# A change to a kernel

A Trainium2 kernel in raw Bass. Each change is traced through the code before it is run; then its result is given, and at the end why.

## The inputs

From the reference program:

~~~python
D_MODEL = 1024
BATCH = 1
SEQ = 256
DEPTH = 1
DEC_BATCH = 8
DEC_SEQ = 1
PAST_LEN = 2048
PAGE_SIZE = 128
MLA_HEADS = 8
Q_LORA = 256
KV_LORA = 128
QK_NOPE = 128
QK_ROPE = 64
V_HEAD = 128
ROPE_THETA = 10000.0
ATTN_SCALE = (QK_NOPE + QK_ROPE) ** -0.5
Q_BLOCK = 128
GLA_HEADS = 4
GLA_DK = 128
GLA_DV = 256
GLA_RANK = 16
GLA_TAU = 16.0
GLA_CHUNK = 64
N_MEM = 256
MEM_HEADS = 4
MEM_HEAD_DIM = 128
N_EXPERTS = 32
TOP_K = 4
D_FF = 1024
SWIGLU_LIMIT = 7.0
SWIGLU_ALPHA = 1.702
EPS = 1e-6
MLA_V_WIDTH = MLA_HEADS * V_HEAD
GLA_K_WIDTH = GLA_HEADS * GLA_DK
GLA_V_WIDTH = GLA_HEADS * GLA_DV
MEM_WIDTH = MEM_HEADS * MEM_HEAD_DIM
IN_SPLITS = (Q_LORA, KV_LORA, QK_ROPE, GLA_K_WIDTH, GLA_K_WIDTH, GLA_V_WIDTH, GLA_V_WIDTH, GLA_RANK, D_MODEL, D_MODEL)
D_IN = Q_LORA + KV_LORA + QK_ROPE + 2 * GLA_K_WIDTH + 2 * GLA_V_WIDTH + GLA_RANK + 2 * D_MODEL
kernel_name = "hybrid_mla_gla_moe_decode_step"
~~~

The reference program's inputs, by name, type and shape:

~~~text
x_prompt: float32 [1, 256, 1024]
x_sample: float32 [8, 1, 1024]
cache_kv_latent: float32 [1, 160, 128, 128]
cache_k_rope: float32 [1, 160, 128, 64]
state_gla: float32 [1, 8, 4, 128, 256]
cache_mem_k: float32 [1, 8, 256, 4, 128]
cache_mem_v: float32 [1, 8, 256, 4, 128]
page_table: int32 [8, 16]
mem_prompt: float32 [1, 256, 1024]
g_attn: float32 [1, 1024]
w_in: float32 [1, 1024, 5584]
g_q: float32 [1, 256]
g_kv: float32 [1, 128]
w_uq: float32 [1, 256, 1536]
w_uk: float32 [1, 128, 8, 128]
w_uv: float32 [1, 128, 8, 128]
w_a2: float32 [1, 16, 512]
b_a: float32 [1, 512]
g_gla: float32 [1, 256]
w_o_mla: float32 [1, 1024, 1024]
w_o_gla: float32 [1, 1024, 1024]
w_out: float32 [1, 1024, 1024]
g_mem: float32 [1, 1024]
w_mk: float32 [1, 1024, 512]
w_mv: float32 [1, 1024, 512]
g_cross: float32 [1, 1024]
w_mq: float32 [1, 1024, 512]
w_mo: float32 [1, 512, 1024]
g_ffn: float32 [1, 1024]
w_router: float32 [1, 1024, 32]
b_router: float32 [1, 32]
w_gate_up: float32 [1, 32, 1024, 2048]
b_gate_up: float32 [1, 32, 2048]
w_down: float32 [1, 32, 1024, 1024]
b_down: float32 [1, 32, 1024]
g_final: float32 [1024]
~~~

## The kernel

This version passes the check below. Parts that the changes do not touch are left out, as marked.

~~~python
from contextlib import ExitStack
import numpy as np
import concourse.bass as bass
from concourse import mybir
ALU = mybir.AluOpType
ACT = mybir.ActivationFunctionType
F32 = mybir.dt.float32
I32 = mybir.dt.int32
U32 = mybir.dt.uint32
AX = mybir.AxisListType.X
P = 128
D = 1024
KC = D // P
PROMPT, SAMPLE = 256, 8
T = PROMPT + SAMPLE
TILES = [(0, 128), (128, 128), (256, 8)]
H_MLA, NOPE, ROPE, LORA = 8, 128, 64, 128
H_GLA, DK, DV, CH = 4, 128, 256, 64
NCH = PROMPT // CH
H_MEM, NMEM = 4, 256
NE, TOPK, DFF = 32, 4, 1024
CAP = 64
SEATS = CAP - SAMPLE
MAX_PASS = -(-PROMPT // SEATS)
# ... lines 25 to 34 left out
GAINS = {"g_attn": 0, "g_mem": 8, "g_cross": 16, "g_ffn": 24, "g_final": 32, "g_q": 40, "g_kv": 42, "g_gla": 43, "b_a": 45}
# ... lines 36 to 41 left out
N_CONST = sum(n for _, n in CONSTS.values())
KEPT = CONSTS["before"][0] + CONSTS["before"][1]
A_NORMED, A_TABLE = 19840, 19840 + KC * T
A_SMALL = A_TABLE + N_CONST - KEPT
MOE_END = 13352
ARENA = MOE_END + 3 * SLOT
assert A_SMALL + 896 + 1024 <= ARENA
def constants():
# ... lines 50 to 78 left out
    pick = np.zeros((8, 8, 32), f)
    for b in range(8):
        pick[b, b] = 1
    put("pick", pick.reshape(8, 256))
# ... lines 83 to 89 stand in the diff
       + ["ga"] + EARLY[0:2] + [f"la{h}" for h in range(4)]
       + [n for h in range(8) for n in EARLY[2 + 2 * h:4 + 2 * h] + AT_UNIT.get(h, []) + [f"att{h}"]]
# ... lines 92 to 101 left out
TURN = (["gains0", "gains1", "uk0", "uk1"] + [f"m{c}" for c in range(8)]
# ... lines 103 to 107 left out
TI = {n: i for i, n in enumerate(TURN)}
# ... lines 109 to 120 left out
def build(nc, ins, outs, consts, gains):
# ... lines 122 to 126 left out
    with ctx:
        sems = {}
        def S(name):
            if name not in sems:
                sems[name] = ctx.enter_context(nc.semaphore("s_" + name))
            return sems[name]
        def sb(name, n, dt=F32, p=P):
            return ctx.enter_context(nc.sbuf_tensor(name, [p, n], dt))
        B = [ctx.enter_context(nc.psum_tensor(f"bank{i}", [P, 512], F32)) for i in range(8)]
# ... lines 136 to 142 left out
        A = sb("arena", ARENA)
        normed = A[:, A_NORMED:A_NORMED + KC * T]
        table = A[:, A_TABLE:A_TABLE + N_CONST - KEPT]
        whole = sb("npass", 4, I32)
# ... lines 147 to 149 left out
        ident, ones = con("ident"), con("ones")
        def slot(n):
            if n < RING_SLOTS:
                return ring[:, n * SLOT:(n + 1) * SLOT]
            o = {6: MOE_END, 7: 0, 8: MOE_END + SLOT, 9: MOE_END + 2 * SLOT}[n]
            return A[:, o:o + SLOT]
        def view(o, n, b=None):
            v = A[:, o:o + n]
            return v if b is None else v.rearrange("p (a b) -> p a b", b=b)
        X = ring[:, 4 * SLOT:6 * SLOT]
# ... lines 160 to 162 left out
        h_T = resid[:].rearrange("p (c t) -> p c t", t=T)
        n_T = normed.rearrange("p (c t) -> p c t", t=T)
# ... lines 165 to 170 stand in the diff
            v = view(o[0], n, b)
            o[0] += n
# ... lines 173 to 188 left out
        own_lat, own_rope = (view(18480 + 256 * i, 256).rearrange("p (b k) -> p b k", k=32) for i in range(2))
# ... lines 190 to 206 left out
        def turned(eng, name):
            eng.wait_ge(turn_sem(name), TI[name] // 2 + 1)
        def lin_done(eng, name):
            eng.wait_ge(S("product_out"), LI[name] + 1)
# ... lines 211 to 217 left out
        def w_ready(eng, name):
            n = RI[name]
            eng.wait_ge(S(f"slot{RING_SLOT[n]}_loaded"), 16 * (len(before_in_slot(n)) + 1))
        x_tok = xview(0, 3072, D)
# ... lines 222 to 225 left out
        X_BANK = [B[i] for i in (0, 1, 2, 3, 7, 4, 5, 6)]
        row_sums = view(14806, 5)
        square_junk = [view(a, 1024) for a in (8384, 9408, 16432, 17456, 11520)]
        lat = [xview(1024 * i, 1024, 128) for i in range(4)]
# ... lines 230 to 236 left out
        gqT, gkT = view(15408, 1056, T), view(15408 + 1056, 1056, T)
        gla, gb = view(2048, 1056, T), view(2048 + 1056, 1056, T)
        gvT = big5
        q_pairs, q_turned = view(6272, 4 * T, T), view(11552, 4 * T, T)
        ge, gtmp = view(17520, 1056, T), xview(4096, 1056, T)
        states = view(2048, 4096).rearrange("p (h c v) -> p h c v", h=H_GLA, c=NCH)
        q_wide = view(18816, 1024).rearrange("p (h b k) -> p h b k", h=H_GLA, k=32)
        o_smp = xview(5152, 256)
        st_buf = [view(2048 + 1024 * i, 1024, DV) for i in range(4)]
# ... lines 246 to 259 stand in the diff
                return [(v_tok[:, c, 512 * g:512 * g + 512], P, (0, 512))]
            return [(vs_tok[32 * g:32 * g + SAMPLE, :], SAMPLE, (0, 512))]
        o_tok = view(12608, 2048, D)
# ... lines 263 to 275 left out
        xshift, xsum, xinv = (view(2560 + 16 * i, 10) for i in range(3))
# ... lines 277 to 289 left out
        wselT = moe_buf(T)
# ... lines 291 to 297 left out
        y_rows = moe_buf(1024)
# ... lines 299 to 312 left out
        def hn_part(i):
            tt, g = ROWS[i]
            n = TILES[tt][1]
            src = row_bank(i)[0:n, :].rearrange("t (p k) -> t k p", k=KC)
# ... lines 317 to 320 left out
        def _(sp):
# ... lines 322 to 328 left out
            for half in range(2):
                for name, w, at in (("gv", w_in, C_GV), ("gg", w_in, C_GG), ("zm", w_in, C_ZM), ("zg", w_in, C_ZG),
                                    ("om", w_o_mla, 0), ("og", w_o_gla, 0), ("wo", w_out, 0)):
# ... lines 332 to 343 stand in the diff
                sp.dma_start(into(RING_SLOT[n], nk, cols), src).then_inc(S(f"slot{RING_SLOT[n]}_loaded"), 16)
                if name == "in_a":
                    sp.dma_start(m_tok, mem_prompt[0].rearrange("(t p) d -> p t d", p=P)).then_inc(S("mem_loaded"), 16)
                    sp.dma_start(table, consts[:, KEPT:]).then_inc(S("const_loaded"), 16)
                    sp.dma_start(wuk, w_uk[0].rearrange("r h n -> r (h n)")).then_inc(S("uk_loaded"), 16)
            def load_expert(n, rows, used=None):
                if used is not None:
                    sp.wait_ge(S(f"slot{n}_used"), used)
                sp.dma_start(slot(n).rearrange("p (c n) -> p c n", n=rows.shape[-1]), rows).then_inc(S(f"slot{n}_loaded"), 16)
            def gate_up_of(e, j):
                if isinstance(e, int):
                    return w_gate_up[0, e].rearrange("(p c) n -> p c n", p=P)[:, 2 * j:2 * j + 2, :]
                return w_gate_up[0, bass.ds(e, 1)].rearrange("o (p c) n -> p (o c) n", p=P)[:, 2 * j:2 * j + 2, :]
# ... lines 357 to 366 left out
            def loads_of_pass(p):
# ... lines 368 to 390 left out
                for i, n in enumerate(LAST_DOWN_SLOT):
                    sp.wait_ge(S(f"slot{n}_used"), p * (NE // 2 + 1) + NE // 2)
                    sp.dma_start(slot(n)[:, 0:2 * D].rearrange("p (c n) -> p c n", n=D), down_of(NE - 1, i // 2)[:, 2 * (i % 2):2 * (i % 2) + 2, :])\
                        .then_inc(S(f"slot{n}_loaded"), 16)
# ... lines 395 to 397 left out
            lin_full(sp, last_reader[1])
            load_expert(1, gate_up_of(0, 1))
            lin_full(sp, last_reader[2])
            load_expert(2, gate_up_of(0, 2))
            lin_full(sp, "xs")
            load_expert(6, gate_up_of(0, 3))
# ... lines 404 to 414 stand in the diff
                load_expert(DOWN_SLOT[h], down_of(0, h))
            loads_of_pass(0)
            sp.wait_ge(S("npass"), 1)
            npass = sp.value_load(whole[0:1, 0:1], min_val=1, max_val=MAX_PASS)
            with sp.If(npass > 1):
# ... lines 420 to 424 left out
            sp.wait_ge(S(f"slot{DOWN_SLOT[0]}_used"), npass * N_DOWN)
            r = GAINS["g_final"]
            sp.dma_start(g_rows, gains[r:r + KC, :].rearrange("(o c) p -> o (c p)", o=1).to_broadcast([P, D])).then_inc(S("g_rows"), 16)
            for tt, (t0, n) in enumerate(TILES):
                dst = y_prompt[0, t0:t0 + n, :] if tt < 2 else y_sample[:, 0, :]
                sp.wait_ge(S("y_rows_out"), tt + 1)
                if tt == 2:
                    sp.wait_ge(S("rstd"), 10)
                sp.dma_start(dst, y_tok[0:n, tt, :]).then_inc(S("y_stored"), 16)
            sp.wait_ge(S("y_stored"), 48)
        @block.gpsimd
        def _(pool):
            pool.dma_start(pages[0:16, 0:8].bitcast(I32), page_table.rearrange("b j -> j b"), allow_slow_non_contiguous=True)\
                .then_inc(S("pages_loaded"), 16)
            pool.wait_ge(S("x_loaded"), 48)
# ... lines 440 to 442 left out
            pool.dma_start(b_r[:], b_router.to_broadcast([P, NE])).then_inc(S("small_loaded"), 16)
# ... lines 444 to 450 stand in the diff
                off = bass.IndirectOffsetOnAxis(ap=idx[:, n // 4 % 2, 4 * (n // 8) + j:4 * (n // 8) + j + 1], axis=0)
                pool.indirect_dma_start(lat[j].rearrange("p a b -> p (a b)"), None, lat_rows, off).then_inc(S(f"lat{j}"), 16)
# ... lines 453 to 455 left out
            pool.wait_ge(S("turn_full"), TI["m7"] + 1)
            for n in range(16):
# ... lines 458 to 460 left out
                if n == 7:
                    turned(pool, "ckvt")
                    turned(pool, "krt")
                    for tt, (t0, m) in enumerate(TILES):
                        dl = o_lat_p[0, 0, t0:t0 + m, :] if tt < 2 else o_lat_s[0, :, 0, :]
                        dr = o_rope_p[0, 0, t0:t0 + m, :] if tt < 2 else o_rope_s[0, :, 0, :]
                        pool.dma_start(dl, ckv_tok[0:m, tt, :]).then_inc(S("stored"), 16)
                        pool.dma_start(dr, kr_tok[0:m, tt, :]).then_inc(S("stored"), 16)
            for n in range(16):
# ... lines 470 to 474 left out
                if n == 3:
                    for tt in range(2):
                        turned(pool, f"mkt{tt}")
                        pool.dma_start(o_memk_p[0, 0, tt * P:(tt + 1) * P].rearrange("p h d -> p (h d)"), mk_tok[tt]).then_inc(S("mem_k_stored"), 16)
# ... lines 479 to 493 stand in the diff
            pool.dma_start(o_state_p[0, 0].rearrange("h k v -> k h v"), states[:, :, NCH - 1, :]).then_inc(S("state_p_out"), 16)
# ... lines 495 to 498 left out
            pool.wait_ge(S("turn_full"), TI["xk7_0"] + 1)
# ... lines 500 to 502 left out
            pool.wait_ge(S("y_rows"), 4)
            pool.dma_start(y_rows[0:32, :], b_down[0]).then_inc(S("b_down"), 16)
            for j in range(4):
                pool.dma_start(b_gu[32 * j:32 * j + 32, :], b_gate_up[0, :, 512 * j:512 * j + 512]).then_inc(S("b_gate_up"), 16)
            pool.wait_ge(S("stored"), 16 * 7)
# ... lines 508 to 510 left out
        def _(pe):
# ... lines 512 to 522 left out
            def turn(name, parts):
                assert TURN[order[1]] == name, name
                order[1] += 1
                i = TI[name]
                if i >= 2:
                    pe.wait_ge(turn_sem(name), i // 2)
                for at, src in parts:
                    k, m = src.shape[0], src.shape[-1]
                    r = src.base_partition()
                    mm = nc.tensor.transpose(turn_bank(name)[0:m, at:at + k], src, ident[r:r + k, r:r + k])
                mm.then_inc(S("turn_full"), 1)
            def norm(k, src, nchunk, width, groups=1):
                pe.wait_ge(S("squares"), squares_before(k) + 1)
                for g in range(groups):
                    for c in range(nchunk):
                        mm = nc.tensor.matmul(B[4 + g][:, 0:width], ones, src[:, (g * nchunk + c) * width:(g * nchunk + c + 1) * width],
                                              start=(c == 0), stop=(c == nchunk - 1))
                mm.then_inc(S("square_sums"), 1)
            def norm_chunk(k, c, width=T):
                pe.wait_ge(S("squares"), squares_before(k) + c + 1)
                mm = nc.tensor.matmul(B[4][:, 0:width], ones, squares[:, c * width:(c + 1) * width], start=(c == 0), stop=(c == KC - 1))
                if c == KC - 1:
                    mm.then_inc(S("square_sums"), 1)
            def w(name, nk, cols):
                return slot(RING_SLOT[RI[name]])[:, 0:nk * cols].rearrange("p (c n) -> p c n", c=nk)
            def project(names, ring_name, nk, cols, rhs, width=T, m=P, first=0):
                w_ready(pe, ring_name)
                for j, name in enumerate(names):
                    a = first + m * j
                    open_bank(name)
                    for k in range(nk):
# ... lines 554 to 563 stand in the diff
                    turned(pe, f"gains{c - 6}")
                for tt, (t0, n) in enumerate(TILES):
                    mm = nc.tensor.transpose(X_BANK[c][:, t0:t0 + n], x_tok[0:n, tt, c * P:(c + 1) * P], ident[0:n, 0:n])
# ... lines 567 to 585 left out
            mm.then_inc(S("square_sums"), 1)
# ... lines 587 to 648 left out
            def past_scores(g):
                pe.wait_ge(S("keys_turned"), 8 * g + 8)
                for c in range(6):
                    for j in range(4):
                        for a in range(4):
                            rows = slice(32 * a, 32 * a + 32)
# ... lines 655 to 687 left out
            for h in range(H_GLA):
                lin(f"la{h}", [(w_a2_sb[:, 128 * h:128 * h + 128], ga)], T)
            def turn_at_unit(u):
                if u in (1, 2):
# ... lines 692 to 707 stand in the diff
            def pair_scores(k):
                if k == 0:
# ... lines 710 to 716 left out
                for qb, cols in QUERY_BLOCKS:
                    for odd in range(2):
                        half = slice(ROPE * odd, ROPE * odd + ROPE)
# ... lines 720 to 733 left out
            def past_values(i):
# ... lines 735 to 737 left out
                for j in range(4):
                    pe.wait_ge(S(f"lat{j}"), 16 * (5 + i))
# ... lines 740 to 749 left out
            for u in range(8):
# ... lines 751 to 763 left out
                        values_up(int(name[2]))
# ... lines 765 to 784 stand in the diff
                mm.then_inc(S("state_read"), 1)
            def chunk_scores(tt):
                pe.wait_ge(S("gla_qk"), 1)
                open_bank(f"A{tt}")
                for h in range(H_GLA):
                    for odd in range(2):
                        t0 = P * tt + CH * odd
                        mm = nc.tensor.matmul(lin_bank(f"A{tt}")[CH * odd:CH * odd + CH, CH * h:CH * h + CH], gkT[:, h, t0:t0 + CH],
                                              gqT[:, h, t0:t0 + CH], start=True, stop=True)
# ... lines 794 to 806 stand in the diff
                turn(f"ko{tt}", [(128 * h, gtmp[:, h, P * tt:P * tt + P]) for h in range(H_GLA)])
            turned(pe, "ko0")
            turned(pe, "ko1")
            for h in range(H_GLA):
# ... lines 811 to 814 left out
                for tt in range(2):
                    for odd in range(2):
                        rows = slice(CH * odd, CH * odd + CH)
# ... lines 818 to 830 left out
            for tt in range(2):
                for pair in range(2):
                    name = f"go{2 * tt + pair}"
                    open_bank(name)
                    for h in (2 * pair, 2 * pair + 1):
                        at = DV * (h % 2)
                        for odd in range(2):
                            rows = slice(CH * odd, CH * odd + CH)
                            mm = nc.tensor.matmul(lin_bank(name)[rows, at:at + DV], AT[rows, tt, h, :], v_tok[rows, tt, DV * h:DV * h + DV],
                                                  start=True, stop=(tt + odd == 0))
                        for odd in range(2):
                            c = 2 * tt + odd
                            rows = slice(CH * odd, CH * odd + CH)
# ... lines 844 to 868 left out
            for h in range(4):
                open_bank(f"mq{h}")
                for k in range(KC):
                    if h == 0:
                        pe.wait_ge(S("gained"), k + 1)
                    mm = nc.tensor.matmul(lin_bank(f"mq{h}")[:, 0:T], w("mq", 8, 512)[:, k, P * h:P * h + P], n_T[:, k, :],
# ... lines 875 to 881 stand in the diff
                for qb in range(2):
# ... lines 883 to 950 left out
            def turn_row_tile(i):
                tt, g = ROWS[i]
                t0, n = TILES[tt]
# ... lines 954 to 958 left out
            def keep_clock(n):
                for _ in range(n):
                    nc.tensor.transpose(B[3][:, 0:P], ident, ident)
# ... lines 962 to 964 left out
                mm = nc.tensor.matmul(lin_bank("lg")[NE * (k % 4):NE * (k % 4) + NE, 0:T], w_r[:, NE * k:NE * k + NE], n_T[:, k, :], start=(k < 4), stop=(k >= 4))
# ... lines 966 to 972 stand in the diff
            for tt, (t0, n) in enumerate(TILES):
                lin(f"lt{tt}", [(rstd2[:, 0, t0:t0 + n], eyes[:, 0:NE])], NE, n)
            turned(pe, "xp2")
            turned(pe, "xp3")
# ... lines 977 to 982 left out
            nc.tensor.matmul(ranks[:, 0:2 * NE], con("before"), take_wide[:, NE:3 * NE], start=False, stop=False)
            nc.tensor.matmul(ranks[:, 2 * NE:3 * NE], ones, take[:, 0, :], start=False, stop=True).then_inc(S("product_full"), 1)
# ... lines 985 to 1126 left out
            def rows_of_residual(tt):
                t0, n = TILES[tt]
# ... lines 1129 to 1132 left out
            def add_to_rows(done):
                for tt, (t0, n) in enumerate(TILES):
                    for g in range(2):
                        mm = nc.tensor.matmul(Y_BANK[tt][g][0:n, :], wselT[:, t0:t0 + n], y_rows[:, 512 * g:512 * g + 512], start=False, stop=True)
                        if done:
                            mm.then_inc(S(done), 1)
            def experts(p):
                expert_pair(0, p, True)
                with pe.Fori(1, NE // 2 - 1) as q:
                    expert_pair(q, p, False)
# ... lines 1143 to 1148 stand in the diff
                    pe.wait_ge(S("weights_copied"), p * (NE // 2) + 1)
                    add_to_rows(None)
                    pe.wait_ge(S("selected"), p * (NE // 2) + 1)
                    pe.wait_ge(S("x_pair"), p * NE)
# ... lines 1153 to 1161 stand in the diff
            order = [0]
            steps = [0]
            def link(ins):
                steps[0] += 1
                ins.then_inc(S("act_step"), 1)
                act.wait_ge(S("act_step"), steps[0])
            def out(name, dst, func=ACT.Copy, m=P, width=T, src=None, **kw):
# ... lines 1169 to 1171 left out
                nc.scalar.activation(dst, lin_bank(name)[0:m, 0:width] if src is None else src, func, **kw).then_inc(S("product_out"), 1)
            def gain(c, n, name):
                act.wait_ge(S("resid_added"), KC * n + c + 1)
                nc.scalar.activation(n_T[:, c, :], h_T[:, c, :], ACT.Copy, scale=gT[:, GAINS[name] + c:GAINS[name] + c + 1]).then_inc(S("gained"), 1)
            def turn_out(name, parts):
                assert TI[name] % 2 == 1, name
                act.wait_ge(S("turn_full"), TI[name] + 1)
                for dst, m, (a, b) in parts:
                    ins = nc.scalar.copy(dst, turn_bank(name)[0:m, a:b])
                ins.then_inc(S("turned_by_act"), 1)
# ... lines 1182 to 1187 stand in the diff
                act.wait_ge(S("x_turned"), c + 1)
                nc.scalar.activation(n_T[:, c, :], X_BANK[c][:, 0:T], ACT.Copy, scale=gT[:, GAINS["g_attn"] + c:GAINS["g_attn"] + c + 1])\
                    .then_inc(S("x_gained"), 1)
            def square_rows(i, src, n):
                nc.scalar.activation(square_junk[i][0:n, :], src, ACT.Square, scale=float(D ** -0.5), accum_out=row_sums[0:n, i:i + 1])\
# ... lines 1193 to 1198 left out
            act.wait_ge(S("x_loaded"), 48)
# ... lines 1200 to 1207 left out
            for c in range(1, KC, 2):
                act.wait_ge(S("turn_full"), TI[f"m{c}"] + 1)
# ... lines 1210 to 1299 left out
            for h in range(8):
# ... lines 1301 to 1310 left out
                for name in AT_UNIT.get(h, []):
# ... lines 1312 to 1318 left out
                    else:
                        out(name, big2[:, :, PROMPT + 4 * i:PROMPT + 4 * i + 4],
# ... lines 1321 to 1328 stand in the diff
                out(f"A{tt}", AT[:, tt].rearrange("p h t -> p (h t)"), width=256)
            for tt in range(2):
                if TI[f"ko{tt}"] % 2:
                    turn_out(f"ko{tt}", [(ko_tok[:, tt, :], P, (0, 512))])
            act.wait_ge(S("gla_inverse"), 1)
            link(nc.scalar.activation(gla_scale[:, 8:9], gla_scale[:, 8:9], ACT.Sqrt))
            nc.scalar.activation(o_smp, SCORE_BANK[:, 0:DV], ACT.Copy, scale=gla_scale[:, 8:9]).then_inc(S("o_sample"), 1)
# ... lines 1336 to 1344 left out
            out("spick", gla_out.rearrange("p (h j) t -> p j h t", j=2)[:, :, :, PROMPT:T],
                src=lin_bank("spick")[:, 0:64].rearrange("p (j h b) -> p j h b", j=2, h=H_GLA))
# ... lines 1347 to 1356 left out
            for c in range(KC):
                out(f"zm{c}", sig_zm[:, c, :], ACT.Sigmoid)
                if c == 3:
                    for h in range(H_GLA):
                        if TI[f"gt{h}"] % 2:
                            act.wait_ge(S("turn_full"), TI[f"gt{h}"] + 1)
                            for j in range(2):
                                ins = nc.scalar.activation(gla_out[:, 2 * h + j, 0:PROMPT], turn_bank(f"gt{h}")[:, DV * j:DV * j + DV], ACT.Copy,
                                                           scale=gT[:, GAINS["g_gla"] + j:GAINS["g_gla"] + j + 1])
# ... lines 1366 to 1408 left out
            for g in range(2):
                out(f"xpv{g}", xov[g], width=512, scale=xinv[:, 8:9])
            probs_out(2)
            probs_out(3)
# ... lines 1413 to 1419 stand in the diff
                tt = ROWS[i][0]
                nc.scalar.activation(dst, src, ACT.Copy, scale=rstd_tok[0:TILES[tt][1], tt:tt + 1]).then_inc(S("rows_copied"), 1)
# ... lines 1422 to 1428 left out
            nc.scalar.activation(rstd_tok[0:SAMPLE, 2:3], rstd_tok[0:SAMPLE, 2:3], ACT.Sqrt).then_inc(S("rstd"), 1)
# ... lines 1430 to 1432 left out
            order[0] += 4
# ... lines 1434 to 1441 stand in the diff
                    nc.scalar.copy(xg[:, 4 * half:4 * half + 4, :].rearrange("p k (e c) -> p k e c", e=2)[:, :, :, 0:SEATS],
                                   B[2 + 3 * half][:].rearrange("p (k e c) -> p k e c", k=4, e=2)[:, :, :, 0:SEATS]).then_inc(S("x_pair"), 1)
                    if half == 0 and isinstance(g, int) and g == 0:
# ... lines 1445 to 1449 left out
            def hidden_out(n):
                act.wait_ge(S("hidden_turned"), n + 1)
                nc.scalar.copy(hT.rearrange("p a b -> p (a b)"), B[3][:]).then_inc(S("hT"), 1)
            def sigmoid(n):
                act.wait_ge(S("gate"), n + 1)
                nc.scalar.activation(sg, gate, ACT.Sigmoid, scale=1.702).then_inc(S("sigmoid"), 1)
            def down_out(p, e, odd):
                if isinstance(e, int) and e >= N_DOWN:
                    act.wait_ge(S(f"slot{LAST_DOWN_SLOT[-1]}_used"), (p + 1) * (NE // 2 + 1))
                else:
                    act.wait_ge(S(f"slot{DOWN_SLOT[1]}_used"), p * N_DOWN + e + 1)
                for half in range(1 if isinstance(e, int) and e == NE - 1 else 2):
                    nc.scalar.copy(y_rows[CAP * odd:CAP * odd + CAP, 512 * half:512 * half + 512], B[4][CAP * half:CAP * half + CAP, :])\
                        .then_inc(S("y_rows"), 1)
            def expert_pair(q, p, first, last=False):
# ... lines 1465 to 1476 left out
                nc.scalar.copy(wselT, B[6][:, 0:T]).then_inc(S("weights_copied"), 1)
                if last:
                    sigmoid(n + 1)
# ... lines 1480 to 1485 stand in the diff
                expert_pair(NE // 2 - 1, p, False, True)
# ... lines 1487 to 1489 left out
            act.wait_ge(S("npass"), 1)
            npass = act.value_load(whole[0:1, 0:1], min_val=1, max_val=MAX_PASS)
# ... lines 1492 to 1495 left out
            def squares_of_rows(tt, g):
                i, n = 2 * tt + g, TILES[tt][1]
                act.wait_ge(S("sum_rows"), i + 1)
                nc.scalar.activation(y_junk[0:n, i, :], Y_BANK[tt][g][0:n, :], ACT.Square, scale=float(D ** -0.5),
                                     accum_out=y_mean[0:n, i:i + 1]).then_inc(S("sum_squared"), 1)
            def root_of_rows(tt):
                n = TILES[tt][1]
                act.wait_ge(S("inverse"), 7 + tt)
                nc.scalar.activation(y_mean[0:n, 6 + tt:7 + tt], y_mean[0:n, 6 + tt:7 + tt], ACT.Sqrt).then_inc(S("rstd"), 1)
# ... lines 1505 to 1517 left out
        def _(dve):
            V = nc.vector
            steps = [0]
            def link(ins):
                steps[0] += 1
                ins.then_inc(S("dve_step"), 1)
                dve.wait_ge(S("dve_step"), steps[0])
            def turn_out(name, parts):
                assert TI[name] % 2 == 0, name
                dve.wait_ge(S("turn_full"), TI[name] + 1)
                for dst, m, (a, b) in parts:
                    ins = V.tensor_copy(dst, turn_bank(name)[0:m, a:b])
                ins.then_inc(S("turned_by_dve"), 1)
            def square(src, dst):
                V.tensor_tensor(dst, src, src, ALU.mult).then_inc(S("squares"), 1)
            def square_chunk(src, c, width):
                V.tensor_tensor(squares[:, c * width:(c + 1) * width], src, src, ALU.mult).then_inc(S("squares"), 1)
# ... lines 1535 to 1631 left out
            for odd in range(2):
                half = slice(64 * odd, 64 * odd + 64)
# ... lines 1634 to 1705 left out
            def recurrence_step(u):
# ... lines 1707 to 1709 left out
                if u in (4, 5):
                    for h in (2 * u - 8, 2 * u - 7):
                        V.tensor_tensor_scan(gb[:, h, 0:PROMPT], con("carry"), gla[:, h, 0:PROMPT], 0.0, ALU.mult, ALU.add).then_inc(S("cumulated"), 1)
# ... lines 1713 to 1718 left out
                if u == 9:
                    lin_done(dve, "gq3")
                    dve.wait_ge(S("decays"), 1)
                    V.tensor_tensor(gqT[:, :, pr], gqT[:, :, pr], ge[:, :, pr], ALU.mult)
                if u == 10:
                    lin_done(dve, "gk3")
                    dve.wait_ge(S("k_factors"), 1)
# ... lines 1726 to 1738 stand in the diff
            def rows_of_unit(u):
                for name in TURN_AT_UNIT.get(u, []):
                    if TI[name] % 2 == 0:
                        turn_out(name, row_parts(name))
# ... lines 1743 to 1757 left out
                recurrence_step(2 * h + 1)
            for b in range(8):
# ... lines 1760 to 1770 stand in the diff
            AT3 = AT.rearrange("p c h t -> p (c h) t")
            link(V.tensor_scalar(AT3, AT3, 3.0e38, -3.0e38, ALU.min, ALU.max))
            V.tensor_tensor(AT3, AT3, bc(con("upto")[:, None, :], [P, 8, CH]), ALU.mult).then_inc(S("gla_scores"), 1)
            for tt in range(2):
                if TI[f"ko{tt}"] % 2 == 0:
# ... lines 1776 to 1798 left out
            for h in range(H_GLA):
                if TI[f"gt{h}"] % 2 == 0:
                    dve.wait_ge(S("turn_full"), TI[f"gt{h}"] + 1)
# ... lines 1802 to 1806 left out
                else:
                    turned(dve, f"gt{h}")
                    V.tensor_tensor(gla_out[:, 2 * h:2 * h + 2, 0:PROMPT], gla_out[:, 2 * h:2 * h + 2, 0:PROMPT],
                                    silu_gg[:, 2 * h:2 * h + 2, 0:PROMPT], ALU.mult).then_inc(S("gla_gated"), 1)
            lin_done(dve, "om7")
            link(V.tensor_tensor(mla_out, mla_out, sig_zm, ALU.mult))
            for c in range(KC):
                lin_done(dve, f"og{c}")
                link(V.tensor_tensor(big2[:, c, :], big2[:, c, :], sig_zg[:, c, :], ALU.mult))
                V.tensor_tensor(mla_out[:, c, :], mla_out[:, c, :], big2[:, c, :], ALU.add).then_inc(S("merged"), 1)
            residuals = [0]
            def add_to_residual(parts_of, between=None):
                for c in range(KC):
# ... lines 1820 to 1826 stand in the diff
                        if c < KC - 1:
                            link(ins)
                        else:
                            ins.then_inc(S("squares"), 1)
                    if between is not None:
                        between(c)
            def evacuated(name, src):
                def part(c):
# ... lines 1835 to 1950 left out
            V.tensor_copy(whole[0:1, 0:1], cnts[0:1, 31 + MAX_PASS:32 + MAX_PASS]).then_inc(S("npass"), 1)
# ... lines 1952 to 1990 left out
                V.tensor_copy(y_rows[CAP:2 * CAP, 512:1024], B[4][CAP:2 * CAP, :]).then_inc(S("y_rows"), 1)
            experts(0)
            dve.wait_ge(S("npass"), 1)
            npass = dve.value_load(whole[0:1, 0:1], min_val=1, max_val=MAX_PASS)
# ... lines 1995 to 2029 left out
def kernel(**inputs):
# ... lines 2031 to 2033 left out
    arrays, ins = {}, []
# ... lines 2035 to 2038 left out
    rows = np.concatenate([np.ascontiguousarray(inputs[name]).reshape(-1, P) for name in GAINS])
    arrays["in_gains"] = rows
    gains = nc.dram_tensor("in_gains", rows.shape, F32, kind="ExternalInput").ap()
    table = constants()
# ... lines 2043 to 2048 left out
~~~

## The check

Each version is built for the chip and then run in the instruction-level simulator with its race detector on. The run must end, and the outputs must be finite and agree with the reference within bounds. A version can fail by a data race, a semaphore race, a deadlock, NaN or inf, wrong values, a read of memory that it has not written, or a refusal by the build. The simulator fills memory that was never written with NaN and refuses most reads of bytes that still belong to an earlier tile. The race detector takes semaphore waits and drains, with what follows from them, as order. Queue order serves between TensorE's matmuls and transposes, except in the row-tile case below; on another engine it does not order a compute instruction's write after an earlier compute instruction's read, whatever the distance. It also counts as data races, when nothing orders them, two engines on one PSUM bank and 32-partition quadrant, reads included; two matmuls from different row tiles of one tiling mode into one bank and quadrant; and two Pool instructions in which different Q7 cores both read or both write the same 16 partitions, the cores being counted from each operand's start partition. A wait on an engine's compute instruction covers its earlier compute instructions. Most reads of SBUF or PSUM bytes last written under another tensor's name are refused, padding included.

## Change 1, to the kernel above

~~~diff
--- before.py
+++ after.py
@@ -83,7 +83,7 @@
     return c
 EARLY = [f"gv{c}" for c in range(4)] + [f"gq{h}" for h in range(4)] + [f"gk{h}" for h in range(4)] + [f"gv{c}" for c in range(4, 8)]
 AT_UNIT = {1: ["pv0"], 2: ["pv1"], 3: ["ol0", "pv2"], 5: ["pv3"], 6: ["ol1"], 7: [f"uv{h}" for h in range(7)]}
-TURN_AT_UNIT = {1: ["P1_0", "P1_1"], 2: ["P1_2", "P1_3"], 5: ["ks"], 7: [f"v{n}" for n in range(6)]}
+TURN_AT_UNIT = {1: ["P1_0", "P1_1"], 2: ["P1_2", "P1_3"], 7: [f"v{n}" for n in (4, 5, 0, 1, 2, 3)]}
 LIN = (["cq0", "cq1", "ckv", "kr", "rotk", "mk0"]
        + [f"qn{h}" for h in range(8)] + [f"qr{j}" for j in range(4)] + [f"rot{j}" for j in range(4)]
        + [f"ql{h}" for h in range(8)] + ["mk1", "qb", "own0", "own1", "rep0", "rep1", "mk2", "mk3", "mv0", "mv1"]
@@ -165,6 +165,7 @@
         memk = view(0, 1024, NMEM)
         memv = view(1024, 1024, 512)
         squares = view(2048, 2112)
+        row_squares = [view(A_TABLE + T * i, T) for i in range(2)]
         big2, big3, big4, big5 = (view(4160 + 2112 * i, 2112, T) for i in range(4))
         o = [12608]
         def small(n, b=None):
@@ -246,14 +247,13 @@
         v_tok = xview(0, 2048, D)
         ko_tok = xview(2048, 1024, 512)
         AT = xview(3072, 512).rearrange("p (c h t) -> p c h t", c=2, h=H_GLA)
-        vs_tok, ks_tok, row_mask = view(A_SMALL + 256, 512), A[0:64, 14816:15072], view(15072, 32)
-        k_rows = slot(3)[0:64, 0:2048].rearrange("p (b n) -> p b n", b=SAMPLE)
+        vs_tok = view(A_SMALL + 256, 512)
+        v_wide = [slot(3)[:, 1024 * i:1024 * i + 1024] for i in range(4)]
+        v_rows = nc.dram_tensor("v_rows", (SAMPLE, H_GLA * DV), F32, kind="Internal").ap()
         def row_parts(name):
             if name[0] == "P":
                 c = int(name[3])
                 return [(past[:, 1, 512 * c:512 * c + 512], P, (0, 512))]
-            if name == "ks":
-                return [(ks_tok[32 * g:32 * g + SAMPLE, :], SAMPLE, (256 * g, 256 * g + 256)) for g in range(2)]
             n = int(name[1])
             c, g = n // 2, n % 2
             if n < 4:
@@ -332,12 +332,10 @@
                     trunk[f"{name}{half}"] = (w_cols(w, at + 512 * half, 512), 8, 512)
             sp.dma_start(C[:], consts[:, 0:KEPT]).then_inc(S("units_loaded"), 16)
             sp.dma_start(gain_rows[0:N_GAINS, :], gains).then_inc(S("gains_loaded"), 16)
-            for tt, (t0, n) in enumerate(TILES):
-                src = x_prompt[0, t0:t0 + n, :] if tt < 2 else x_sample[:, 0, :]
-                sp.dma_start(x_tok[0:n, tt, :], src).then_inc(S("x_loaded"), 16)
+            sp.dma_start(x_tok[:, 0, :], x_prompt[0, 0:P, :]).then_inc(S("x_loaded"), 16)
             for n, (name, _) in enumerate(RING):
                 if name == "zm0":
-                    sp.wait_ge(S("kv_sample"), 8)
+                    sp.wait_ge(S("kv_sample"), 16)
                 elif before_in_slot(n):
                     lin_full(sp, RING[before_in_slot(n)[-1]][1])
                 src, nk, cols = trunk[name]
@@ -404,11 +402,11 @@
             lin_full(sp, "xpv1")
             load_expert(4, gate_up_of(1, 0))
             load_expert(5, gate_up_of(1, 1))
+            lin_done(sp, "xh3")
+            sp.wait_ge(S("stored"), 16 * 7)
+            load_expert(7, gate_up_of(1, 3))
             lin_full(sp, last_reader[0])
             load_expert(0, gate_up_of(1, 2))
-            sp.wait_ge(S("square_sums"), 5)
-            sp.wait_ge(S("stored"), 16 * 7)
-            load_expert(7, gate_up_of(1, 3))
             lin_full(sp, "lg")
             sp.wait_ge(S("rows_turned"), 6)
             for h in range(2):
@@ -444,7 +442,7 @@
             lat_rows = cache_lat[0].rearrange("n (g t) r -> (n g) (t r)", g=16)
             rope_rows = cache_rope[0].rearrange("n (g t) r -> (n g) (t r)", g=16)
             def store_state(b):
-                pool.wait_ge(S("state_new"), b + 1)
+                pool.wait_ge(S("state_half"), 2 * b + 2)
                 pool.dma_start(o_state_s[0, b].rearrange("h k v -> k h v"), st_buf[b % 4]).then_inc(S(f"state_out{b % 4}"), 16)
             def gather_past(n, with_rope):
                 j = n % 4
@@ -479,15 +477,30 @@
                     lin_done(pool, "mv1")
                     pool.dma_start(o_memv_p[0, 0].rearrange("(t p) h d -> p t (h d)", p=P), memv).then_inc(S("stored"), 16)
             pool.wait_ge(S("gla_qk"), 1)
+            def widen_values(b):
+                if b >= 4:
+                    pool.wait_ge(S("kv_sample"), 2 * (b - 3))
+                pool.dma_start(v_wide[b % 4], v_rows[b:b + 1, :].to_broadcast([P, H_GLA * DV])).then_inc(S(f"lat{b % 4}"), 16)
             for b in range(8):
                 if b == 2:
+                    turned(pool, "v4")
+                    turned(pool, "v5")
+                    for g in range(2):
+                        pool.dma_start(v_rows[:, 512 * g:512 * g + 512], vs_tok[32 * g:32 * g + SAMPLE, :]).then_inc(S("v_rows"), 16)
+                    pool.wait_ge(S("v_rows"), 32)
+                    widen_values(0)
+                    widen_values(1)
                     lin_full(pool, "uv7")
                 if b >= 4:
+                    widen_values(b)
+                    store_state(b - 3)
                     pool.wait_ge(S(f"state_out{b % 4}"), 16)
                     pool.wait_ge(S("state_read"), b - 3)
                 pool.dma_start(st_buf[b % 4], state_gla[0, b].rearrange("h k v -> k h v")).then_inc(S(f"state_in{b % 4}"), 16)
-                if b >= 3:
-                    store_state(b - 3)
+                if b in (2, 3):
+                    widen_values(b)
+                if b == 3:
+                    store_state(0)
             for b in range(5, 8):
                 store_state(b)
             pool.wait_ge(S("states_done"), 1)
@@ -554,10 +567,17 @@
                         mm = nc.tensor.matmul(lin_bank(name)[0:m, 0:width], w(ring_name, nk, cols)[:, k, a:a + m], rhs[:, k, 0:width],
                                               start=(k == 0), stop=(k == nk - 1))
                     mm.then_inc(S("product_full"), 1)
+            def zero_products(n):
+                zeros = own_lat.rearrange("p b k -> p (b k)")
+                for _ in range(n):
+                    nc.tensor.matmul(X_BANK[3][:, 0:P], zeros[:, 0:P], zeros[:, P:2 * P], start=True, stop=True)
+            pe.wait_ge(S("dve_step"), 1)
+            zero_products(5)
             pe.wait_ge(S("units_loaded"), 16)
             pe.wait_ge(S("gains_loaded"), 16)
             turn("gains0", [(0, gain_rows[0:32, :])])
             turn("gains1", [(0, gain_rows[32:N_GAINS, :])])
+            zero_products(5)
             pe.wait_ge(S("x_loaded"), 48)
             for c in range(KC):
                 if c >= 6:
@@ -692,16 +712,13 @@
                     pe.wait_ge(S("past_exp"), 2)
                     for c in (2 * u - 2, 2 * u - 1):
                         turn(f"P1_{c}", [(128 * t, past[:, 1, 512 * c + 128 * t:512 * c + 128 * t + 128]) for t in range(4)])
-                if u == 5:
-                    lin_done(pe, "gk3")
-                    turn("ks", [(128 * h, gkT[:, h, PROMPT:T]) for h in range(H_GLA)])
                 if u == 7:
                     lin_done(pe, "gv7")
+                    for g in range(2):
+                        turn(f"v{4 + g}", [(128 * j, gvT[:, 4 * g + j, PROMPT:T]) for j in range(4)])
                     for tt in range(2):
                         for g in range(2):
                             turn(f"v{2 * tt + g}", [(128 * j, gvT[:, 4 * g + j, P * tt:P * tt + P]) for j in range(4)])
-                    for g in range(2):
-                        turn(f"v{4 + g}", [(128 * j, gvT[:, 4 * g + j, PROMPT:T]) for j in range(4)])
             def values_up(h):
                 w_ready(pe, "uv")
                 lin(f"uv{h}", [(w("uv", 1, 1024)[:, 0, 128 * h:128 * h + 128], big2[:, h, :])], T)
@@ -765,20 +782,10 @@
                 unit_values(u)
             lin_done(pe, "att7")
             values_up(7)
-            turned(pe, "ks")
-            turned(pe, "v4")
-            turned(pe, "v5")
-            def outer_products(b):
-                if b:
-                    pe.wait_ge(S("state_new"), b)
-                pe.wait_ge(S("k_rows"), b + 1)
-                for h in (0, 2, 1, 3):
-                    rows, i = slice(32 * (h // 2), 32 * (h // 2) + SAMPLE), h % 2
-                    mm = nc.tensor.matmul(B[5 + h // 2][:, DV * i:DV * i + DV], k_rows[rows, b, 128 * i:128 * i + 128],
-                                          vs_tok[rows, DV * i:DV * i + DV], start=True, stop=True)
-                mm.then_inc(S("kv_sample"), 1)
+            turned(pe, "v2")
+            turned(pe, "v3")
             def state_times_q(b):
-                pe.wait_ge(S("state_new"), b + 1)
+                pe.wait_ge(S("state_half"), 2 * b + 2)
                 for h in range(H_GLA):
                     mm = nc.tensor.matmul(SCORE_BANK[32 * h:32 * h + 32, 0:DV], q_wide[:, h, b, :], st_buf[b % 4][:, h, :],
                                           start=(b == 0), stop=(b == 7))
@@ -794,13 +801,13 @@
                 mm.then_inc(S("product_full"), 1)
             pe.wait_ge(S("q_wide"), 1)
             for b in range(8):
-                outer_products(b)
                 if b < 6:
                     project([f"gg{b}"], f"gg{b // 4}", 8, 512, n_T, first=128 * (b % 4))
                 else:
                     chunk_scores(b - 6)
-                if b >= 1:
-                    state_times_q(b - 1)
+                if b >= 2:
+                    state_times_q(b - 2)
+            state_times_q(6)
             state_times_q(7)
             pe.wait_ge(S("gla_kout"), 1)
             for tt in range(2):
@@ -875,7 +882,7 @@
                                           start=(k == 0), stop=(k == KC - 1))
                 mm.then_inc(S("product_full"), 1)
                 if h == 0:
-                    norm(5, squares, 1, T)
+                    norm(5, row_squares[0], 1, T)
             def memory_scores(h):
                 if h >= 2:
                     pe.wait_ge(S("x_exped"), h - 1)
@@ -966,7 +973,7 @@
             mm.then_inc(S("product_full"), 1)
             pe.wait_ge(S("squares"), squares_before(6) + 1)
             for tt, (t0, n) in enumerate(TILES):
-                mm = nc.tensor.matmul(B[4][0:n, tt:tt + 1], squares[:, t0:t0 + n], ones[:, 0:1], start=True, stop=True)
+                mm = nc.tensor.matmul(B[4][0:n, tt:tt + 1], row_squares[0][:, t0:t0 + n], ones[:, 0:1], start=True, stop=True)
             mm.then_inc(S("square_sums"), 1)
             lin_done(pe, LIN[LI["lt0"] - 4])
             lin_done(pe, "lg")
@@ -1143,6 +1150,10 @@
                 expert_pair(NE // 2 - 1, p, False, True)
             experts(0)
             npass = pe.value_load(whole[0:1, 0:1], min_val=1, max_val=MAX_PASS)
+            with pe.If(npass < 2):
+                pe.wait_ge(S("y_rows"), 2 * NE + 4)
+                pe.wait_ge(S("weights_copied"), NE // 2 + 1)
+                add_to_rows("sum_rows")
             with pe.If(npass > 1):
                 with pe.Fori(1, npass) as p:
                     pe.wait_ge(S("y_rows"), p * (2 * NE) + 4)
@@ -1153,9 +1164,9 @@
                     gather(0)
                     gather(1)
                     experts(p)
-            pe.wait_ge(S("y_rows"), npass * (2 * NE) + 4)
-            pe.wait_ge(S("weights_copied"), npass * (NE // 2) + 1)
-            add_to_rows("sum_rows")
+                pe.wait_ge(S("y_rows"), npass * (2 * NE) + 4)
+                pe.wait_ge(S("weights_copied"), npass * (NE // 2) + 1)
+                add_to_rows("sum_rows")
             assert order == [len(LIN), len(TURN)]
         @block.scalar
         def _(act):
@@ -1182,6 +1193,8 @@
             def root(k, dst):
                 act.wait_ge(S("inverse"), k)
                 nc.scalar.activation(dst, dst, ACT.Sqrt).then_inc(S("rstd"), 1)
+            act.dma_start(x_tok[:, 1, :], x_prompt[0, P:PROMPT, :]).then_inc(S("x_loaded"), 16)
+            act.dma_start(x_tok[0:SAMPLE, 2, :], x_sample[:, 0, :]).then_inc(S("x_loaded"), 16)
             turn_out("gains1", [(gT[:, 32:N_GAINS], P, (0, N_GAINS - 32))])
             turned(act, "gains0")
             for c in range(KC):
@@ -1321,8 +1334,23 @@
                             src=lin_bank(name)[:, 0:32].rearrange("p (j h) -> p h j", j=4))
                 out(f"att{h}", big2[:, h, 0:PROMPT], width=PROMPT)
             out("uv7", big3[:, 7, :])
+            def outer_products(b):
+                act.wait_ge(S(f"lat{b % 4}"), 16 * (8 + b // 4 + 1))
+                if b == 0:
+                    turned(act, "v2")
+                    turned(act, "v3")
+                for half in range(2):
+                    if b:
+                        act.wait_ge(S("state_half"), 2 * b - 1 + half)
+                    for h in (2 * half, 2 * half + 1):
+                        ins = nc.scalar.activation(B[5 + half][:, DV * (h % 2):DV * (h % 2) + DV], v_wide[b % 4][:, DV * h:DV * h + DV], ACT.Copy,
+                                                   scale=gkT[:, h, PROMPT + b:PROMPT + b + 1])
+                    ins.then_inc(S("kv_sample"), 1)
             for b in range(6):
                 out(f"gg{b}", silu_gg[:, b, :], ACT.Silu)
+                outer_products(b)
+            outer_products(6)
+            outer_products(7)
             act.wait_ge(S("state_read"), 8)
             nc.scalar.activation(gla_junk[:, 0:DV], SCORE_BANK[:, 0:DV], ACT.Square, accum_out=gla_sum[:, 8:9]).then_inc(S("o_sample_squared"), 1)
             for tt in range(2):
@@ -1413,7 +1441,7 @@
             memory_out(2)
             out("xpick", xo[:, :, PROMPT:T], src=lin_bank("xpick")[:, 0:32].rearrange("p (b h) -> p h b", b=8))
             memory_out(3)
-            nc.scalar.activation(xsum[:, 9:10], xinv[:, 8:9], ACT.Sqrt)
+            nc.scalar.activation(table[:, 2 * T:2 * T + 1], ident[:, 0:1], ACT.Sqrt)
             def row_tile_out(i):
                 act.wait_ge(S("rows_turned"), i + 1)
                 dst, src = hn_part(i)
@@ -1434,8 +1462,6 @@
             act.wait_ge(S("top_shifted"), 1)
             nc.scalar.activation(weights, weights, ACT.Exp).then_inc(S("top_exp"), 1)
             order[0] += 1
-            if TI["cwt"] % 2:
-                turn_out("cwt", [(wselT[0:NE, :], NE, (0, T))])
             def gathered(g):
                 for half in range(2):
                     act.wait_ge(S("gathered"), 2 * g + half + 1)
@@ -1480,6 +1506,8 @@
                 down_out(p, 2 * q, 0)
             def experts(p):
                 gathered(p * (NE // 2))
+                if isinstance(p, int) and TI["cwt"] % 2:
+                    turn_out("cwt", [(wselT[0:NE, :], NE, (0, T))])
                 expert_pair(0, p, True)
                 with act.Fori(1, NE // 2 - 1) as q:
                     expert_pair(q, p, False)
@@ -1726,13 +1754,6 @@
                     V.tensor_tensor(gtmp[:, :, pr], gtmp[:, :, pr], gkT[:, :, pr], ALU.mult).then_inc(S("gla_kout"), 1)
                 if u == 11:
                     V.tensor_tensor(gkT[:, :, pr], gkT[:, :, pr], gb[:, :, pr], ALU.mult).then_inc(S("gla_qk"), 1)
-                if u == 10:
-                    V.memset(ks_tok, 0.0)
-                    link(V.tensor_reduce(row_mask, ident.rearrange("p (j e) -> p e j", j=4), AX, ALU.add))
-                if u in (12, 13):
-                    turned(dve, "ks")
-                    for b in range(4 * u - 48, 4 * u - 44):
-                        V.tensor_scalar(k_rows[:, b, :], ks_tok, row_mask[0:64, b:b + 1], None, ALU.mult).then_inc(S("k_rows"), 1)
                 if u == 15:
                     link(V.memset(q_wide, 0.0))
                     V.tensor_copy(q_wide.rearrange("p h b k -> p h (b k)")[:, :, 0:256:33], gqT[:, :, PROMPT:T]).then_inc(S("q_wide"), 1)
@@ -1760,11 +1781,12 @@
                 st = st_buf[b % 4]
                 t = PROMPT + b
                 dve.wait_ge(S(f"state_in{b % 4}"), 16 * (b // 4 + 1))
-                dve.wait_ge(S("kv_sample"), b + 1)
-                for h in range(4):
-                    ins = V.scalar_tensor_tensor(out=st[:, h, :], in0=st[:, h, :], scalar=ge[:, h, t:t + 1],
-                                                 in1=B[5 + h // 2][:, DV * (h % 2):DV * (h % 2) + DV], op0=ALU.mult, op1=ALU.add)
-                ins.then_inc(S("state_new"), 1)
+                for half in range(2):
+                    dve.wait_ge(S("kv_sample"), 2 * b + half + 1)
+                    for h in (2 * half, 2 * half + 1):
+                        ins = V.scalar_tensor_tensor(out=st[:, h, :], in0=st[:, h, :], scalar=ge[:, h, t:t + 1],
+                                                     in1=B[5 + half][:, DV * (h % 2):DV * (h % 2) + DV], op0=ALU.mult, op1=ALU.add)
+                    ins.then_inc(S("state_half"), 1)
             dve.wait_ge(S("o_sample_squared"), 1)
             inverse_of_mean(slice(8, 9))
             lin_done(dve, "A1")
@@ -1820,7 +1842,7 @@
                     residuals[0] += 1
                     V.tensor_tensor(h_T[:, c, :], h_T[:, c, :], parts_of(c), ALU.add).then_inc(S("resid_added"), 1)
                     dve.wait_ge(S("resid_added"), residuals[0])
-                    total, part = squares[:, 0:T], squares[:, T:2 * T]
+                    total, part = row_squares
                     link(V.tensor_tensor(part if c else total, h_T[:, c, :], h_T[:, c, :], ALU.mult))
                     if c:
                         ins = V.tensor_tensor(total, total, part, ALU.add)
~~~

### Trace

1. Inventory, in diff order.
- TURN_AT_UNIT: "ks" removed, v4 and v5 put before v0..v3.
- `row_squares`: two T-wide buffers at the front of `table`.
- Layout: `k_rows`, `ks_tok`, `row_mask` replaced by `v_wide` (four 1024-column parts of slot 3) and DRAM `v_rows`.
- SP: one x load kept; zm0 waits `kv_sample` 16; slot 7 loads after "xh3".
- Pool: `widen_values`, reordered stores, `state_half`.
- PE: `zero_products`; new turn order; outer products gone; `state_times_q` lags by two; norms 5 and 6 read `row_squares`; the last add is split over two Ifs.
- ACT: two x loads, outer products into B[5] and B[6], dummy Sqrt into `table`, cwt copy moved.
- DVE: ks work gone, update in halves, `row_squares`.

2. x loads. One DMA on SP and two on ACT each add 16 to `x_loaded`. PE, ACT and Pool wait 48, the full sum, so no partial count is trusted. The rows are disjoint: tile 0, tile 1, and 8 rows of tile 2. Sound.

3. `zero_products` reads `own_lat`, arena 18480..18735, after `dve_step` 1. Is it written by then? The first linked DVE instruction is in lines left out. `square_junk` stops exactly at 18480, which fits a buffer zeroed early. The output goes to X_BANK[3]=B[3], columns 0..127. The transposes for c=3 overwrite it on the same engine, in queue order, and nothing reads it between. The printed lines show no fault here.

4. Which banks do the turns use? `X_BANK` gives c=6 to B[5] and c=7 to B[6], and `if c >= 6: turned(pe, f"gains{c - 6}")`. So, `cwt` (B[7]) aside, even turns use B[5] and odd turns B[6]. The last two turns before the outer products are now v2 and v3, consecutive and so of both parities. ACT waits for both before its first write at b=0. The bank is free of PE writes and of evacuation reads. The waits on v2 and v3 also cover v0, v1, v4 and v5 by count, so the later `v_tok` reads are covered.

5. ACT and DVE on B[5] and B[6]. At b=0 half 0 ACT writes heads 0 and 1 to B[5], `kv_sample` 1; half 1 gives 2. DVE waits 1 and 2 and raises `state_half` to 1 and 2. At b=1 ACT waits 2b-1+half = 1, then 2. At b=4 it waits 7 and 8; at b=7, 13 and 14. Each is exactly the previous DVE read of that bank. The final counts are 16 and 16. PE's next turns, ko0 and ko1, follow `state_times_q(7)`, which waits `state_half` 16. No collision. Output is fp32, and the scale is a [P,1] SBUF operand, both legal on ACT.

6. Values. Before, the product was k (row b) by v (row b) per head. Now `v_wide[:, DV*h:...]` is v row b on all partitions, scaled by `gkT[:, h, PROMPT+b]`. `v_rows` columns 512g..512g+511 come from rows 32g..32g+7 of `vs_tok`, so heads 2g and 2g+1 land at DV*h. Same product. DVE's factors touch `gkT[:, :, pr]`; the sample columns were the ones used before too. They are ordered: PE waited for gv7 before the v turns, and ACT waits for v2 and v3.

7. `v_rows`: both stores add 16, and Pool waits 32 before the broadcast read. The Trainium skill's DMA page requires just this: a wait on the full completion count before a dependent DMA, since one queue does not order them.

8. `lat{j}` counts. Past values wait up to 16*(5+3)=128. The new wait is 16*(8+0+1)=144 for b<4 and 160 for b>=4. Can the widening increments satisfy an older wait? Pool issues them after v4 and v5, turned at unit 7, while ol1 is due at unit 6; PE had consumed the older counts. For b=4 Pool waits `kv_sample` 2, so ACT has passed 144 and finished reading `v_wide[0]`. For b=7 it waits 8. Unambiguous.

9. Slot 3. The earlier code wrote `k_rows` at steps 12 and 13; widening now starts later, after unit 7's turns v4 and v5. It is wider, 4096 columns over all partitions, but a ring content there had to be dead already. zm0 then waits `kv_sample` 16, all ACT reads. Exact ring assignments are left out.

10. Can Pool deadlock? b=3 stores 0 (`state_half` 2). b=4 widens 4, stores 1 (`state_half` 4), waits `state_out0` 16 and `state_read` 1. PE reads state 0 at its b=2 trip, after gg2, with no need of state 4. b=5 stores 2 and needs read 2, at PE's b=3. b=7 stores 4: `state_half` 10 needs state 4 and v 4, both issued at b=4, plus gg4 on ACT. The stores 5, 6, 7 follow. Each state is stored once, and no cycle forms.

11. Removed DVE ks wait: `q_wide` (18816..19839) overlaps `own_rope` (18736..18991). Is the memset at u=15 still after its reads? u=10 has `lin_done(dve, "gk3")`, and own0 and own1 precede gk3 in LIN, so yes.

12. `row_squares` covers table columns 0..527, and the dummy Sqrt column 528. Which constants sit there is left out; pick is put last. The dummy comes after out("xpick"). Slot 9 spans 21544..25639 and contains the table at 21952. If it is a DOWN_SLOT, its load waits for `rows_turned` 6. The sixth row tile needs all gained chunks, and the printed norm-6 matmuls directly follow the router ones, so the load falls after the reads. The ACT dummy precedes ACT's ffn gains, on which PE depended.

13. Slot 7 (0..4095) now loads after xh3's product_out and the 7 stores. `xinv` and `xsum` at 2560 are there; their old late user, the dummy Sqrt, has moved, and the norms no longer use 2048. memk and memv are finished with xh3. The early load has no printed late reader.

14. Parity shift: dropping "ks" flips later turns. ko, gt and cwt are guarded by TI tests. cwt sits in B[7]; if it is odd, ACT copies it after `gathered(0)`, which uses B[2] and B[5]. A PE wait on cwt before gather(0) would deadlock, but those lines are left out. Odd cwt needs no bank that gather(0) uses.

15. PE's end: for npass=1 the branch waits 68 and 17, equal to the old formula; for more, the old waits run inside the second If. Exactly one branch adds "sum_rows".

16. No printed line fails. The riskiest new access is ACT's write of B[5] and B[6], closed by `turned(act, "v2")`, `turned(act, "v3")` and the `state_half` waits. Residual risk lies in the constants' order, the first DVE step and the cwt order. A pass is expected.

Verdict before the run: it passes the check (chance of passing: 73 in 100).

### Result

The version passed the check. It also gave the right result on a Trainium2 chip.

## Why change 1 passed

A near version failed with a data race:

~~~text
RaceCondition: Single-core race (core 0)
WRITE(arena) without proper synchronization with prior op READ(arena) which is Activation instruction #301, but this WRITE is only synchronized with Activation instructions through #300. The current op is SDMA packets on HWDGE queue of SP (qSPDynamicHW) engines 0,1,2,3,4,5,6,7,8,9,10,11,12,13,14,15 (#35 on engine 0).
Prior Instruction I-5128 : ACT Activation out=[dt.float32@arena_set+2585:[[25640, 128], [1, 1]]] in=[dt.float32@arena_set+2600:[[25640, 128], [1, 1]], 0, 1, 0] func=ActivationFunctionType.Sqrt 
[cut]
~~~

From that version to this one:

~~~diff
--- before.py
+++ after.py
@@ -1442,5 +1442,5 @@
             out("xpick", xo[:, :, PROMPT:T], src=lin_bank("xpick")[:, 0:32].rearrange("p (b h) -> p h b", b=8))
             memory_out(3)
-            nc.scalar.activation(xsum[:, 9:10], xinv[:, 8:9], ACT.Sqrt)
+            nc.scalar.activation(table[:, 2 * T:2 * T + 1], ident[:, 0:1], ACT.Sqrt)
             def row_tile_out(i):
                 act.wait_ge(S("rows_turned"), i + 1)
~~~

The likeliest break is the load into slot 7. `o = {..., 7: 0, ...}` puts it at arena 0, and (25640 - 13352) / 3 gives SLOT = 4096, so it covers 0..4095. The change issues it after `lin_done(sp, "xh3")` and `stored` and drops the `square_sums` wait.

The near version still ran `nc.scalar.activation(xsum[:, 9:10], xinv[:, 8:9], ACT.Sqrt)`. It writes 2560+16+9 = 2585 and reads 2560+32+8 = 2600, the addresses in the message. It follows `memory_out(3)` on ACT. The message has the SP DMA ordered only through Activation #300, while the Sqrt is #301. Likely #300 is xh3's evacuation.

Here the Sqrt writes `table[:, 2 * T:2 * T + 1]`, column 21952 + 528 = 22480, and reads `ident`: both outside 0..4095. The residual sums also left `squares` (2048..4159) for `row_squares` (21952..22479), with norms 5 and 6 following, so dropping the `square_sums` wait exposes no sum either.

The rule, from the message, is that a DMA's write must be synchronized with an earlier ACT read of its bytes, and a wait on one ACT instruction does not cover the next. In the kernel before the change the same Sqrt stood beside a later load, placed after `lin_full(sp, last_reader[0])` and `square_sums` 5; which of these covered it is left out.

The trace in hindsight. Step 13 decided it: `xinv` and `xsum` lie in slot 7, their late user, the dummy Sqrt, has moved, and the norms have left 2048. Step 16 ranked the B[5]/B[6] handoff as riskier; its counts recompute (waits 7 and 8 at b=4, 13 and 14 at b=7, final 16), but the near failure was in slot 7.

Steps 3, 9, 12 and 14 leaned on left-out lines: the first linked DVE instruction, the slot 3 ring history, the constants' order with the slot 9 load, and the place of PE's wait on cwt. The pass settles these for the checker; the separate chip run shows only a right result there.

To carry over. When a load into a reused slot is moved earlier, list every access to its columns by address, including dummy table-warming activations just after the evacuation that the new wait covers, and check that each is covered or has moved out of the slot.
